# A change to a kernel

A Trainium2 kernel in Tile for eight cores. Each change is traced through the code before it is run; then its result is given, and at the end why.

## The inputs

From the reference program:

~~~python
D_MODEL = 2048
BATCH = 1
SEQ = 512
DEPTH = 1
P_DIM = 256
CONV_CH = 1024
CONV_WIDTH = 31
ATTN_HEADS = 8
ATTN_HEAD_DIM = 64
ATTN_V_DIM = 2 * ATTN_HEAD_DIM
Q_BLOCK = 128
N_BRANCHES = 2
PEER_HEADS = 8
PEER_N_KEYS = 128
PEER_N_EXPERTS = PEER_N_KEYS * PEER_N_KEYS
PEER_KEY_DIM = 256
PEER_HALF = PEER_KEY_DIM // 2
PEER_TOPK = 16
TOKEN_BLOCK = 128
LN_EPS = 1e-5
ALPHA = (2.0 * DEPTH) ** 0.25
BETA = (8.0 * DEPTH) ** -0.25
COL_CONV = 2 * CONV_CH
COL_Q = ATTN_HEADS * 2 * ATTN_HEAD_DIM
COL_K = ATTN_HEADS * 2 * ATTN_HEAD_DIM
COL_V = ATTN_HEADS * ATTN_V_DIM
COL_GATE = N_BRANCHES * D_MODEL
IN_COLS = COL_CONV + COL_Q + COL_K + COL_V + COL_GATE
SPLITS = (COL_CONV, COL_CONV + COL_Q, COL_CONV + COL_Q + COL_K, COL_CONV + COL_Q + COL_K + COL_V)
kernel_name = "hybrid_conv_diffattn_peer_deepnorm"
~~~

## The kernel

This version passes the check below.

~~~python
import math
import concourse.bass as bass
import concourse.tile as tile
from concourse import mybir
BF = mybir.dt.bfloat16
F16 = mybir.dt.float16
F32 = mybir.dt.float32
U32 = mybir.dt.uint32
ACT = mybir.ActivationFunctionType
ALU = mybir.AluOpType
AXX = mybir.AxisListType.X
GROUPS = [list(range(8))]
ALL = ("core_a", "core_b", "hbm")
ALPHA = 2.0 ** 0.25
LAM_INIT = 0.8 - 0.6 * math.exp(0.0)
EPS = 1e-5
KB = 1024
ND = 2
def input_shard_spec():
    return {
        "conv_dw_w": (None, None, None, ALL),
        "conv_dw_b": (None, ALL),
        "conv_ln_g": (None, ALL),
        "conv_ln_b": (None, ALL),
        "conv_w_out": (None, None, ALL),
        "attn_w_o": (None, None, ALL),
        "w_out": (None, None, ALL),
        "ln1_g": (None, ALL),
        "ln1_b": (None, ALL),
        "peer_w_q": (None, None, ALL),
        "peer_sub_keys": (None, ALL, None, None, None),
        "peer_v": (None, ALL, None),
        "ple_w_proj": (None, None, ALL),
        "ple_w_gate": (None, None, ALL),
        "ple_b_gate": (None, ALL),
    }
def kernel(tc, ins, outs):
    with tc.sbuf_pool(name="big", bufs=1) as big, tc.sbuf_pool(name="sm", bufs=1) as sm, \
            tc.psum_pool(name="ps", bufs=1) as psp:
        with tc.manual_schedule(engines={mybir.EngineType.SP, mybir.EngineType.PE, mybir.EngineType.Pool}):
            _emit(tc, ins, outs, big, sm, psp)
def _emit(tc, ins, outs, big, sm, psp):
    nc = tc.nc
    V, S, G, T, SY = nc.vector, nc.scalar, nc.gpsimd, nc.tensor, nc.sync
    def send(out, in_, **pat):
        with tc.collective(replica_groups=GROUPS, shared_outs=[out], sems=1) as cc:
            inc = cc.remote_dma_broadcast_einops(out, in_, remote_sem=cc.sems[0], **pat)
            cc.wait_inc(cc.sems[0], inc, acquire=[out])
    O_UT, O_W, O_A, O_B, O_C, O_E, O_US = 0, 48 * KB, 112 * KB, 128 * KB, 144 * KB, 160 * KB, 176 * KB
    def bt(shape, dt, name, off):
        return big.tile(shape, dt, name=name, offset=off)
    def mm_ps(name="mm", shape=(128, 512), dt=F32):
        return psp.tile(list(shape), dt, name=name, tag="mm", bufs=4)
    def tr_ps(shape, dt, name="tr"):
        return psp.tile(list(shape), dt, name=name, tag="tr", bufs=2)
    def sm_ps(shape, dt, name="smp"):
        return psp.tile(list(shape), dt, name=name, tag="smp", bufs=2)
    def ts(out, in0, s1, op0, s2=None, op1=ALU.bypass):
        return V.tensor_scalar(out=out, in0=in0, scalar1=s1, scalar2=s2, op0=op0, op1=op1)
    idb = sm.tile([128, 128], BF, name="idb")
    G.memset(idb[:], 0.0)
    G.affine_select(out=idb[:], in_=idb[:], compare_op=ALU.not_equal, fill=1.0, base=0, pattern=[[-1, 128]], channel_multiplier=1)
    xn = bt([128, 4, 2048], BF, "xn", O_A)
    def load_x(b):
        SY.dma_start(out=xn[:, b, :], in_=ins["x"][0, b * 128:(b + 1) * 128, :])
    load_x(0)
    load_x(1)
    pid = nc.partition_id()
    dwr = sm.tile([31, 128], BF, name="dwr")
    S.dma_start(out=dwr[:], in_=ins["conv_dw_w"][0, :, 0, :])
    vecs = sm.tile([128, 14], BF, name="vecs")
    lamv = bt([128, 4, 64], BF, "lamv", O_C + 7 * KB + 512)
    def load_small():
        for j, nm in ((0, "conv_dw_b"), (1, "conv_ln_g"), (2, "conv_ln_b"), (3, "attn_subln_g")):
            SY.dma_start(out=vecs[:, j:j + 1], in_=ins[nm][0].rearrange("(p o) -> p o", o=1))
        for j, nm in enumerate(("attn_lambda_q1", "attn_lambda_k1", "attn_lambda_q2", "attn_lambda_k2")):
            SY.dma_start(out=lamv[:, j, :], in_=ins[nm][0:1, :].to_broadcast([128, 64]))
        for br in range(2):
            SY.dma_start(
                out=vecs[:, 8 + 2 * br:10 + 2 * br],
                in_=ins["b_gate"][0, bass.ds(pid * 256 + 2048 * br, 256)].rearrange("(m p) -> p m", p=128),
            )
        for j, nm in ((4, "ln1_g"), (6, "ln1_b"), (12, "ple_b_gate")):
            SY.dma_start(out=vecs[:, j:j + 2], in_=ins[nm][0].rearrange("(m p) -> p m", p=128))
    w_in = ins["w_in"][0].rearrange("(k p) c -> p k c", p=128)
    wsl = {}
    woff = {"q": 16, "k": 20, "v": 24, "a": 28, "g": 32}
    for nm, c0 in (("a", 0), ("g", 1024), ("q", 2048), ("k", 3072), ("v", 4096)):
        t = bt([128, 16, 128], BF, "w" + nm, O_W + woff[nm] * KB)
        SY.dma_start(out=t[:], in_=w_in[:, :, bass.ds(pid * 128 + c0, 128)])
        wsl[nm] = t
        if nm == "a":
            load_x(2)
            load_x(3)
        if nm == "k":
            load_small()
    wgt = []
    for br in range(2):
        t = bt([128, 16, 256], BF, f"wgt{br}", O_W + (36 + 8 * br) * KB)
        SY.dma_start(out=t[:], in_=w_in[:, :, bass.ds(pid * 256 + (5120 + 2048 * br), 256)])
        wgt.append(t)
    def slot(i):
        return i * 4 * KB if i < 12 else O_US + (i - 12) * 4 * KB
    raw_slot = list(range(14)) + [0, 14]
    ut_slot = [14] + list(range(13)) + [1, 2]
    us_tiles = []
    def load_us(i):
        us = bt([128, 2048], BF, f"us{i}", slot(raw_slot[i]))
        SY.dma_start(out=us[:], in_=ins["peer_u"][0, bass.ds(pid * 2048 + i * 128, 128), :])
        us_tiles.append(us)
    xc = bt([128, 4, 256], BF, "xc", O_C + 4 * KB)
    SY.dma_start(out=xc[:], in_=ins["x"][0, :, bass.ds(pid * 256, 256)].rearrange("(b p) c -> p b c", p=128))
    keys = bt([128, 2, 128], BF, "keys", O_C + 7 * KB)
    SY.dma_start(out=keys[:], in_=ins["peer_sub_keys"][0, 0].rearrange("c n d -> n c d"))
    cwo = bt([128, 8, 256], BF, "cwo", O_W + 56 * KB)
    awo = bt([128, 8, 256], BF, "awo", O_W + 52 * KB)
    wout = bt([128, 16, 256], BF, "wout", O_E)
    wq = bt([128, 16, 256], BF, "wqp", O_E + 8 * KB)
    load_us(0)
    load_us(1)
    SY.dma_start(out=cwo[:], in_=ins["conv_w_out"][0].rearrange("(k p) c -> p k c", p=128))
    SY.dma_start(out=awo[:], in_=ins["attn_w_o"][0].rearrange("(k p) c -> p k c", p=128))
    load_us(2)
    SY.dma_start(out=wout[:], in_=ins["w_out"][0].rearrange("(k p) c -> p k c", p=128))
    load_us(3)
    SY.dma_start(out=wq[:], in_=ins["peer_w_q"][0].rearrange("(k p) c -> p k c", p=128))
    vslot = [5, 6, 7, 8, 0, 1, 2, 3, 12, 13, 14, 15, 4, 9, 10, 11]
    Vt = {}
    def load_v(i):
        Vt[i] = bt([128, 2048], BF, f"v{i}", O_W + vslot[i] * 4 * KB)
        SY.dma_start(out=Vt[i][:], in_=ins["peer_v"][0, i * 128:(i + 1) * 128, :])
    def late(src, us=(), vs=()):
        for i in us:
            G.tensor_copy(bt([1, 2], F16, f"gu{i}", slot(raw_slot[i]))[0:1, 0:1], src)
            load_us(i)
        for i in vs:
            G.tensor_copy(bt([1, 2], F16, f"gv{i}", O_W + vslot[i] * 4 * KB)[0:1, 0:1], src)
            load_v(i)
    idh = sm.tile([128, 128], F16, name="idh")
    V.tensor_copy(idh[:], idb[:])
    msk = sm.tile([128, 128], BF, name="msk")
    G.memset(msk[:], 0.0)
    G.affine_select(out=msk[:], in_=msk[:], compare_op=ALU.is_ge, fill=-1e30, base=0, pattern=[[-1, 128]], channel_multiplier=1)
    slt = sm.tile([1, 8], F32, name="slt")
    for h in range(8):
        G.memset(slt[0:1, h:h + 1], 2.0 ** (2 - h))
    alf = bt([1, 512], F32, "alf", O_C + 12 * KB)
    G.iota(alf[:], pattern=[[1, 512]], base=0, channel_multiplier=0, allow_small_or_imprecise_dtypes=True)
    alr = bt([1, 512], F16, "alr", O_C + 6 * KB)
    ts(alr[:], alf[:], slt[0:1, bass.ds(pid, 1)], ALU.mult)
    ones = sm.tile([1, 128], F16, name="ones")
    G.memset(ones[:], 1.0)
    e2f = sm.tile([128, 2, 2], F16, name="e2f")
    G.memset(e2f[:], 0.0)
    G.memset(e2f[:, 0, 0:1], 1.0)
    G.memset(e2f[:, 1, 1:2], 1.0)
    e2b = sm.tile([128, 2, 2], BF, name="e2b")
    V.tensor_copy(e2b[:], e2f[:])
    pari = sm.tile([16, 1], U32, name="pari")
    G.iota(pari[:], pattern=[[0, 1]], base=0, channel_multiplier=1)
    ts(pari[:], pari[:], 1, ALU.bitwise_and)
    sel2 = sm.tile([16, 2], F32, name="sel2")
    V.tensor_copy(sel2[:, 1:2], pari[:])
    ts(sel2[:, 0:1], sel2[:, 1:2], -1.0, ALU.mult, 1.0, ALU.add)
    par16 = sm.tile([128, 1], U32, name="par16")
    G.iota(par16[:], pattern=[[0, 1]], base=0, channel_multiplier=1)
    ts(par16[:], par16[:], 4, ALU.logical_shift_right, 1, ALU.bitwise_and)
    mk2 = sm.tile([128, 2], F32, name="mk2")
    V.tensor_copy(mk2[:, 1:2], par16[:])
    ts(mk2[:, 0:1], mk2[:, 1:2], -1.0, ALU.mult, 1.0, ALU.add)
    io16 = sm.tile([128, 128], F16, name="io16")
    G.iota(io16[:], pattern=[[1, 128]], base=0, channel_multiplier=0, allow_small_or_imprecise_dtypes=True)
    io8 = sm.tile([128, 128, 8], F16, name="io8")
    S.copy(io8[:], io16[:].unsqueeze(2).to_broadcast([128, 128, 8]))
    tki = bt([128, 129], U32, "tki", O_C + 8 * KB)
    G.iota(tki[:, 0:128], pattern=[[1, 128]], base=0, channel_multiplier=0)
    G.iota(tki[:, 128:129], pattern=[[0, 1]], base=0, channel_multiplier=1)
    ts(tki[:], tki[:], 1, ALU.logical_shift_right, 15, ALU.bitwise_and)
    tkf = bt([128, 129], F32, "tkf", O_C + 9 * KB)
    V.tensor_copy(tkf[:], tki[:])
    b8 = sm.tile([128, 128], F32, name="b8")
    ts(b8[:], tkf[:, 0:128], tkf[:, 128:129], ALU.is_equal, 1.0 / 2048.0, ALU.mult)
    xT = bt([128, 16, 512], BF, "xT", O_W)
    pa = mm_ps("pa")
    pg = mm_ps("pg")
    def xtr(b):
        for hf in range(2):
            p = tr_ps([128, 8, 128], BF)
            for kk in range(8):
                k = hf * 8 + kk
                T.transpose(p[:, kk, :], xn[:, b, k * 128:(k + 1) * 128], idb[:])
            dst = xT[:, hf * 8:hf * 8 + 8, b * 128:(b + 1) * 128]
            if hf == 0:
                V.tensor_copy(dst, p[:])
            else:
                S.copy(dst, p[:])
    def projx(p, w, b):
        for k in range(16):
            T.matmul(p[:, b * 128:(b + 1) * 128], lhsT=wsl[w][:, k, :], rhs=xT[:, k, b * 128:(b + 1) * 128], start=(k == 0), stop=(k == 15))
    xtr(0)
    p = sm_ps([128, 32], BF, "dwp")
    T.transpose(p[:, 0:31], dwr[:], idb[0:31, 0:31])
    dwf = sm.tile([128, 31], F32, name="dwf")
    ts(dwf[:], p[:, 0:31], 0.5, ALU.mult)
    xtr(1)
    projx(pa, "a", 0)
    projx(pa, "a", 1)
    xtr(2)
    xtr(3)
    projx(pa, "a", 2)
    projx(pa, "a", 3)
    for b in range(4):
        projx(pg, "g", b)
    diag = bt([128, 31, 128], BF, "diag", O_B)
    for w in range(31):
        ts(diag[:, w, :], idb[:], dwf[:, w:w + 1], ALU.mult)
    def proj(w, c0=0):
        p = mm_ps("pj")
        for k in range(16):
            T.matmul(p[:], lhsT=w[:, k, c0:c0 + 128], rhs=xT[:, k, :], start=(k == 0), stop=(k == 15))
        return p
    def rsqrt(out, x, n, name):
        y = sm.tile([128, n], F32, name="rsy" + name)
        t = sm.tile([128, n], F32, name="rst" + name)
        ts(t[:].bitcast(U32), x.bitcast(U32), 1, ALU.logical_shift_right)
        ts(y[:].bitcast(U32), t[:].bitcast(U32), -1.0, ALU.mult, float(0x5F3759DF), ALU.add)
        for it in range(2):
            V.tensor_mul(t[:], y[:], y[:])
            V.scalar_tensor_tensor(out=t[:], in0=t[:], scalar=-0.5, in1=x, op0=ALU.mult, op1=ALU.mult)
            V.scalar_tensor_tensor(out=out if it == 1 else y[:], in0=t[:], scalar=1.5, in1=y[:], op0=ALU.add, op1=ALU.mult)
    vf = sm.tile([128, 24], F32, name="vf")
    ls = sm.tile([128, 4], F32, name="ls")
    lt = bt([128, 2, 64], F32, "lt", O_C + 14 * KB)
    V.tensor_copy(vf[:, 0:12], vecs[:, 0:12])
    ts(vf[:, 12:14], vf[:, 1:3], 0.5, ALU.mult)
    ts(vf[:, 14:18], vf[:, 8:12], 0.5, ALU.mult)
    ts(vf[:, 18:19], vf[:, 3:4], 1.0 - LAM_INIT, ALU.mult)
    V.tensor_mul(lt[:], lamv[:, 0:4:2, :], lamv[:, 1:4:2, :])
    V.tensor_reduce(out=ls[:, 0:2], in_=lt[:], axis=AXX, op=ALU.add)
    S.activation(out=ls[:, 0:2], in_=ls[:, 0:2], func=ACT.Exp)
    V.tensor_sub(ls[:, 2:3], ls[:, 1:2], ls[:, 0:1])
    ts(ls[:, 3:4], ls[:, 2:3], -LAM_INIT, ALU.add)
    tg = bt([128, 512], F32, "tg", O_B + 8 * KB)
    S.activation(out=tg[:], in_=pg[:], func=ACT.Tanh, scale=0.5)
    hp = bt([128, 544], F16, "hp", O_B + 10 * KB)
    V.memset(hp[:, 0:30], 0.0)
    V.scalar_tensor_tensor(out=hp[:, 30:542], in0=tg[:], scalar=1.0, in1=pa[:], op0=ALU.add, op1=ALU.mult)
    pq = proj(wsl["q"])
    qT = bt([128, 512], F16, "qT", O_B + 12 * KB)
    S.copy(qT[:], pq[:])
    def stats_send(pairs, n, name, off):
        p = sm_ps([2, n], F32, "st")
        for i, (v, q) in enumerate(pairs):
            T.matmul(p[:], lhsT=e2f[:, 0, :], rhs=v, start=(i == 0), stop=False)
            T.matmul(p[:], lhsT=e2b[:, 1, :], rhs=q, start=False, stop=(i == len(pairs) - 1))
        st = bt([2, n], F32, "st" + name, off)
        V.tensor_copy(st[:], p[:])
        sg = bt([16, n], F32, "sg" + name, off + n * 4)
        send(sg[:], st[:], repeat="R p f -> S (R p) f")
        return sg
    def stats_tok(sg, nb, n, eps, name):
        p = sm_ps([128, nb, 2], F32, "tk")
        for b in range(nb):
            T.matmul(p[:, b, :], lhsT=sg[:, b * 128:(b + 1) * 128], rhs=sel2[:], start=True, stop=True)
        mv = sm.tile([128, 2, nb], F32, name="mv" + name)
        ts(mv[:].rearrange("p k b -> p b k"), p[:], 1.0 / n, ALU.mult)
        mr = sm.tile([128, 2, nb], F16, name="mr" + name)
        V.tensor_copy(mr[:, 0, :], mv[:, 0, :])
        var = sm.tile([128, nb], F32, name="var" + name)
        V.tensor_mul(var[:], mv[:, 0, :], mv[:, 0, :])
        V.tensor_sub(var[:], mv[:, 1, :], var[:])
        ts(var[:], var[:], 0.0, ALU.max, eps, ALU.add)
        rsqrt(mr[:, 1, :], var[:], nb, name)
        return mr
    def stats_bc(dst, mr, kind, nb):
        for b in range(nb):
            T.matmul(dst[:, b * 128:(b + 1) * 128], lhsT=mr[:, kind, b:b + 1].to_broadcast([128, 128]), rhs=idh[:], start=True, stop=True)
    pk = proj(wsl["k"])
    kT = bt([128, 512], F16, "kT", O_B + 13 * KB)
    S.copy(kT[:], pk[:])
    pv = proj(wsl["v"])
    vT = bt([128, 512], F16, "vT", O_B + 14 * KB)
    S.copy(vT[:], pv[:])
    fillq = []
    def fill(n):
        for _ in range(min(n, len(fillq))):
            fillq.pop(0)()
    conv = {}
    def conv_step(w):
        if w == 0:
            conv["p"] = sm_ps([128, 512], F32, "pc")
        T.matmul(conv["p"][:], lhsT=diag[:, w, :], rhs=hp[:, w:w + 512], start=(w == 0), stop=(w == 30))
        if w == 30:
            c32 = bt([128, 512], F32, "c32", O_B + 8 * KB)
            S.activation(out=c32[:], in_=conv["p"][:], func=ACT.Identity, bias=vf[:, 0:1])
            c16 = bt([128, 512], F16, "c16", O_B + 4 * KB)
            V.tensor_copy(c16[:], c32[:])
            csq = bt([128, 512], BF, "csq", O_B + 5 * KB)
            S.activation(out=csq[:], in_=c32[:], func=ACT.Square)
            conv["c"] = (c32, c16, csq)
    for w in range(31):
        fillq.append(lambda w=w: conv_step(w))
    gt = bt([128, 4, 512], F16, "gt", O_C)
    gps = {}
    def gate_step(j, k):
        br, m = j // 2, j % 2
        if k == 0:
            gps[j] = mm_ps("pj")
        T.matmul(gps[j][:], lhsT=wgt[br][:, k, m * 128:(m + 1) * 128], rhs=xT[:, k, :], start=(k == 0), stop=(k == 15))
        if k == 15:
            S.activation(out=gt[:, j, :], in_=gps[j][:], func=ACT.Tanh, scale=0.5, bias=vf[:, 14 + j:15 + j])
    for j in range(4):
        for k in range(16):
            fillq.append(lambda j=j, k=k: gate_step(j, k))
    zs = sm.tile([128, 4, 2], F32, name="zs")
    nmx = sm.tile([128, 4, 2], F32, name="nmx")
    oss = sm.tile([128, 4], F32, name="oss")
    fac = sm.tile([128, 8], F32, name="fac")
    es = {}
    def scores(b):
        L = (b + 1) * 128
        for m in range(2):
            s = mm_ps("sc")
            r0 = 64 * m
            T.matmul(s[:, 0:L], lhsT=qT[r0:r0 + 64, b * 128:(b + 1) * 128], rhs=kT[r0:r0 + 64, 0:L], start=True, stop=False)
            T.matmul(s[:, 0:L], lhsT=ones[:], rhs=alr[:, 0:L], start=False, stop=False)
            T.matmul(s[:, b * 128:L], lhsT=idb[:], rhs=msk[:], start=False, stop=True)
            V.tensor_reduce(out=nmx[:, b, m:m + 1], in_=s[:, 0:L], axis=AXX, op=ALU.max)
            ts(nmx[:, b, m:m + 1], nmx[:, b, m:m + 1], -0.125, ALU.mult)
            e = bt([128, 512], F16, f"e{b}{m}", O_C + 8 * KB + (2 * (b % 2) + m) * KB)
            S.activation(out=e[:, 0:L], in_=s[:, 0:L], func=ACT.Exp, scale=0.125, bias=nmx[:, b, m:m + 1], accum_out=zs[:, b, m:m + 1])
            es[b, m] = e
    aws = {}
    def combine(b):
        L = (b + 1) * 128
        rz = fac[:, 2 * b:2 * b + 1]
        V.reciprocal(rz, zs[:, b, 1:2])
        V.scalar_tensor_tensor(out=rz, in0=rz, scalar=zs[:, b, 0:1], in1=ls[:, 3:4], op0=ALU.mult, op1=ALU.mult)
        aw = bt([128, 512], F16, f"aw{b}", O_C + (12 + b % 2) * KB)
        V.scalar_tensor_tensor(out=aw[:, 0:L], in0=es[b, 1][:, 0:L], scalar=rz, in1=es[b, 0][:, 0:L], op0=ALU.mult, op1=ALU.add)
        p = tr_ps([128, 4, 128], F16)
        for kb in range(b + 1):
            T.transpose(p[:, kb, :], aw[:, kb * 128:(kb + 1) * 128], idh[:])
        aT = bt([128, 4, 128], F16, f"aT{b}", O_C + (14 + b % 2) * KB)
        V.tensor_copy(aT[:, 0:b + 1, :], p[:, 0:b + 1, :])
        aws[b] = aT
    def attend(b):
        for kb in range(b + 1):
            T.matmul(po[:, b * 128:(b + 1) * 128], lhsT=aws[b][:, kb, :], rhs=vn[:, kb, :], start=(kb == 0), stop=(kb == b))
    go = bt([128, 8, 512], F16, "go", O_A + 8 * KB)
    gc = bt([128, 8, 512], F16, "gc", O_A)
    scores(0)
    scores(1)
    vn = bt([128, 4, 128], F16, "vn", O_B + 15 * KB)
    p = tr_ps([128, 4, 128], F16)
    for b in range(4):
        T.transpose(p[:, b, :], vT[:, b * 128:(b + 1) * 128], idh[:])
    V.tensor_copy(vn[:], p[:])
    uts = {}
    def utr(i, act=False):
        ut = bt([128, 16, 128], BF, f"ut{i}", slot(ut_slot[i]))
        for hf in range(2):
            p = tr_ps([128, 8, 128], BF)
            for kk in range(8):
                k = hf * 8 + kk
                T.transpose(p[:, kk, :], us_tiles[i][:, k * 128:(k + 1) * 128], idb[:])
            if hf == 0 and not act:
                V.tensor_copy(ut[:, 0:8, :], p[:])
            else:
                S.copy(ut[:, hf * 8:hf * 8 + 8, :], p[:])
        uts[i] = ut
    fill(10)
    po = sm_ps([128, 512], F32, "po")
    combine(0)
    scores(2)
    fill(11)
    combine(1)
    attend(0)
    scores(3)
    fill(10)
    combine(2)
    attend(1)
    fill(6)
    c32, c16, csq = conv["c"]
    csg = stats_send([(c16[:], csq[:])], 512, "c", O_W + 60 * KB)
    late(csg[0:1, 0:1], (4, 5, 6, 7))
    combine(3)
    attend(2)
    fill(10)
    attend(3)
    osc = bt([128, 512], F32, "osc", O_B)
    r0t = sm.tile([128, 4], F32, name="r0t")
    V.reciprocal(r0t[:], zs[:, :, 0])
    for b in range(4):
        S.activation(out=osc[:, b * 128:(b + 1) * 128], in_=po[:, b * 128:(b + 1) * 128], func=ACT.Square, scale=r0t[:, b:b + 1], accum_out=oss[:, b:b + 1])
    ts(oss[:], oss[:], 1.0 / 128.0, ALU.mult, EPS, ALU.add)
    rs = sm.tile([128, 4], F32, name="rso")
    rsqrt(rs[:], oss[:], 4, "o")
    V.tensor_mul(rs[:], rs[:], r0t[:])
    on = bt([128, 4, 128], F16, "on", O_B + 2 * KB)
    V.tensor_tensor(out=on[:], in0=po[:].rearrange("p (b v) -> p b v", b=4), in1=rs[:].unsqueeze(2).to_broadcast([128, 4, 128]), op=ALU.mult)
    fill(8)
    cmr = stats_tok(csg, 4, 1024.0, EPS, "c")
    xcT = bt([128, 2, 512], BF, "xcT", O_W + 16 * KB)
    p = tr_ps([128, 2, 512], BF)
    for m in range(2):
        for b in range(4):
            T.transpose(p[:, m, b * 128:(b + 1) * 128], xc[:, b, m * 128:(m + 1) * 128], idb[:])
    nc.any.tensor_copy(xcT[:], p[:])
    fill(6)
    p = tr_ps([128, 4, 128], F16)
    for b in range(4):
        T.transpose(p[:, b, :], on[:, b, :], idh[:])
    oT = bt([128, 512], F16, "oT", O_B + 3 * KB)
    ts(oT[:], p[:].rearrange("p b v -> p (b v)"), vf[:, 18:19], ALU.mult)
    send(go[:], oT[:], repeat="R p f -> S p R f")
    cmu = mm_ps("cmu")
    crs = mm_ps("crs")
    stats_bc(cmu, cmr, 0, 4)
    stats_bc(crs, cmr, 1, 4)
    V.tensor_sub(c32[:], c32[:], cmu[:])
    V.tensor_mul(c32[:], c32[:], crs[:])
    th = bt([128, 512], F32, "th", O_B + 6 * KB)
    S.activation(out=th[:], in_=c32[:], func=ACT.Tanh, scale=vf[:, 12:13], bias=vf[:, 13:14])
    ts(c32[:], c32[:], vf[:, 12:13], ALU.mult, vf[:, 13:14], ALU.add)
    cn = bt([128, 512], F16, "cn", O_C + 14 * KB)
    V.scalar_tensor_tensor(out=cn[:], in0=th[:], scalar=1.0, in1=c32[:], op0=ALU.add, op1=ALU.mult)
    send(gc[:], cn[:], repeat="R p f -> S p R f")
    late(gc[0:1, 0, 0:1], (8, 9, 10, 11), (0,))
    keyT = sm.tile([128, 2, 128], BF, name="keyT")
    p = tr_ps([128, 2, 128], BF)
    for c in range(2):
        T.transpose(p[:, c, :], keys[:, c, :], idb[:])
    nc.any.tensor_copy(keyT[:], p[:])
    fill(64)
    def branches(h):
        t0 = 256 * h
        ps = []
        for nm, w, g in (("yc", cwo, gc), ("ya", awo, go)):
            p = mm_ps(nm, (128, 2, 256))
            for m in range(2):
                for k in range(8):
                    T.matmul(p[:, m, :], lhsT=w[:, k, m * 128:(m + 1) * 128], rhs=g[:, k, t0:t0 + 256], start=(k == 0), stop=(k == 7))
            ps.append(p)
        m0 = bt([128, 2, 256], F32, f"m0{h}", O_C + 8 * KB)
        V.scalar_tensor_tensor(out=m0[:], in0=gt[:, 0:2, t0:t0 + 256], scalar=1.0, in1=ps[0][:], op0=ALU.add, op1=ALU.mult)
        m1 = bt([128, 2, 256], F32, f"m1{h}", O_C + 10 * KB)
        V.scalar_tensor_tensor(out=m1[:], in0=gt[:, 2:4, t0:t0 + 256], scalar=1.0, in1=ps[1][:], op0=ALU.add, op1=ALU.mult)
        mx = bt([128, 2, 256], F16, f"mx{h}", O_C + (12 + h) * KB)
        V.tensor_add(mx[:], m0[:], m1[:])
        mg = bt([128, 8, 2, 256], F16, f"mg{h}", O_B + 8 * KB * h)
        send(mg[:].rearrange("p r m t -> p r (m t)"), mx[:].rearrange("p m t -> p (m t)"), repeat="R p f -> S p R f")
        return mg
    def zmm(h, mg, mid=None):
        t0 = 256 * h
        zps = mm_ps("z", (128, 2, 256))
        for m in range(2):
            if m and mid:
                mid()
            for k in range(16):
                T.matmul(zps[:, m, :], lhsT=wout[:, k, m * 128:(m + 1) * 128], rhs=mg[:, k // 2, k % 2, :], start=(k == 0), stop=(k == 15))
        z2 = bt([128, 2, 256], F32, f"z2{h}", O_W + (36 + 2 * h) * KB)
        V.scalar_tensor_tensor(out=z2[:], in0=xcT[:, :, t0:t0 + 256], scalar=2.0 * ALPHA, in1=zps[:], op0=ALU.mult, op1=ALU.add)
        z16 = bt([128, 2, 256], F16, f"z16{h}", O_W + (40 + h) * KB)
        V.tensor_copy(z16[:], z2[:])
        zq = bt([128, 2, 256], BF, f"zq{h}", O_W + (42 + h) * KB)
        S.activation(out=zq[:], in_=z2[:], func=ACT.Square)
        return z2, [(z16[:, m, :], zq[:, m, :]) for m in range(2)]
    x1T = bt([128, 16, 512], F16, "x1T", O_C)
    def norm1(h, z2, mr):
        bc = mm_ps("bc", (128, 2, 256))
        stats_bc(bc[:, 0, :], mr, 0, 2)
        stats_bc(bc[:, 1, :], mr, 1, 2)
        V.tensor_tensor(out=z2[:], in0=z2[:], in1=bc[:, 0:1, :].to_broadcast([128, 2, 256]), op=ALU.subtract)
        V.tensor_tensor(out=z2[:], in0=z2[:], in1=bc[:, 1:2, :].to_broadcast([128, 2, 256]), op=ALU.mult)
        x1c = bt([128, 2, 256], F16, f"x1c{h}", O_W + (44 + h) * KB)
        for m in range(2):
            ts(x1c[:, m, :], z2[:, m, :], vf[:, 4 + m:5 + m], ALU.mult, vf[:, 6 + m:7 + m], ALU.add)
        send(x1T[:, :, 256 * h:256 * h + 256].rearrange("p (r m) t -> p r m t", r=8), x1c[:], repeat="R p m t -> S p R m t")
    pnT = bt([128, 2, 4, 128], BF, "pnT", O_A + 3 * KB)
    eT = bt([128, 2, 512], F16, "eT", O_A + 14 * KB)
    def ple_t():
        p = tr_ps([128, 2, 4, 128], BF)
        for k in range(2):
            for b in range(4):
                T.transpose(p[:, k, b, :], pn[:, b, k * 128:(k + 1) * 128], idb[:])
        S.copy(pnT[:], p[:])
    def ple_e():
        for m in range(2):
            p = sm_ps([128, 512], F32, "e")
            for k in range(2):
                T.matmul(p[:], lhsT=pw[:, k, m * 128:(m + 1) * 128], rhs=pnT[:, k].rearrange("p b t -> p (b t)"), start=(k == 0), stop=(k == 1))
            S.mul(eT[:, m, :], p[:], 0.5)
    utr(0)
    mgA = branches(0)
    mgB = branches(1)
    pw = bt([128, 2, 256], BF, "pw", O_A + 2 * KB)
    SY.dma_start(out=pw[:], in_=ins["ple_w_proj"][0].rearrange("(k p) c -> p k c", p=128))
    pn = bt([128, 4, 256], BF, "pn", O_A)
    SY.dma_start(out=pn[:], in_=ins["p"][0, 0].rearrange("(b p) c -> p b c", p=128))
    late(mgB[0:1, 0, 0, 0:1], (12,))
    utr(1)
    z2A, zpA = zmm(0, mgA)
    utr(2)
    sgA = []
    z2B, zpB = zmm(1, mgB, lambda: sgA.append(stats_send(zpA, 256, "z0", O_W + 60 * KB)))
    late(sgA[0][0:1, 0:1], (13,), (1,))
    mrA = stats_tok(sgA[0], 2, 2048.0, 4.0 * EPS, "z0")
    utr(3, True)
    sgB = stats_send(zpB, 256, "z1", O_W + 62 * KB)
    late(sgB[0:1, 0:1], (), (2, 3))
    ple_t()
    utr(4, True)
    norm1(0, z2A, mrA)
    mrB = stats_tok(sgB, 2, 2048.0, 4.0 * EPS, "z1")
    ple_e()
    utr(5, True)
    norm1(1, z2B, mrB)
    late(x1T[0:1, 0, 511:512], (), (4,))
    load_us(14)
    load_us(15)
    for i in range(5, 12):
        load_v(i)
    utr(6, True)
    utr(7)
    Wall = bt([128, 16, 512], F16, "Wall", O_B)
    qpT = bt([128, 2, 512], F16, "qpT", O_A + 8 * KB)
    sc = bt([128, 4, 2, 128], F32, "scr", O_A)
    def qp(h):
        p = mm_ps("qp", (128, 2, 256))
        for c in range(2):
            for k in range(16):
                T.matmul(p[:, c, :], lhsT=wq[:, k, c * 128:(c + 1) * 128], rhs=x1T[:, k, 256 * h:256 * h + 256], start=(k == 0), stop=(k == 15))
        S.copy(qpT[:, :, 256 * h:256 * h + 256], p[:])
    def qs(h):
        for b in (2 * h, 2 * h + 1):
            p = sm_ps([128, 2, 128], F32, "sps")
            for c in range(2):
                T.matmul(p[:, c, :], lhsT=qpT[:, c, b * 128:(b + 1) * 128], rhs=keyT[:, c, :], start=True, stop=True)
            S.copy(sc[:, b, :, :], p[:])
    hps = {}
    NC = 128 * ND
    def hmm(i, hook=None):
        if i % 2 == 0:
            hps[i // 2] = mm_ps("h", (128, 2, 256))
        for k in range(16):
            T.matmul(hps[i // 2][:, i % 2, :], lhsT=uts[i][:, k, :], rhs=x1T[:, k, 0:NC], start=(k == 0), stop=(k == 15))
            if hook:
                hook(k)
    def hact(i):
        S.activation(out=Wall[:, i:i + 2, 0:NC], in_=hps[i // 2][:], func=ACT.Gelu_apprx_tanh)
    x1ss, x1os = {}, {}
    def own(q):
        return x1T[:, :, bass.ds(pid * 16 + q * 128, 16)]
    def own_cp(b):
        x1ss[b] = bt([128, 2, 4, 16, 2], F16, f"x1s{b}", O_A + 12 * KB + 512 * b)
        for m in range(2):
            S.copy(x1ss[b][:, m].rearrange("p n t s -> p n s t"), own(b).rearrange("p (n s m) t -> p m n s t", n=4, s=2)[:, m])
    def own_tr(b):
        p = tr_ps([128, 2, 128], F16)
        for m in range(2):
            T.transpose(p[:, m, :], x1ss[b][:, m].rearrange("p n t s -> p (n t s)"), idh[:])
        x1os[b] = bt([128, 256], F16, f"x1o{b}", slot(5) + 2 * KB + 512 * b)
        S.copy(x1os[b][:], p[:].rearrange("p m c -> p (m c)"))
    xds, x1reps = {}, {}
    def rep_cp(q):
        xds[q] = bt([128, 16, 8, 16], F16, f"xd{q}", O_E + 4 * KB * (q - 2))
        S.copy(xds[q][:], own(q).unsqueeze(2).to_broadcast([128, 16, 8, 16]))
    def rep_tr(q):
        xr = bt([128, 2048], F16, f"xr{q}", O_E + 4 * KB * q)
        for hf in range(2):
            p = tr_ps([128, 8, 128], F16)
            for kk in range(8):
                T.transpose(p[:, kk, :], xds[q][:, hf * 8 + kk].rearrange("p r t -> p (r t)"), idh[:])
            S.copy(xr[:, hf * 1024:hf * 1024 + 1024], p[:].rearrange("p k c -> p (k c)"))
        x1reps[q] = xr
    val = sm.tile([128, 4, 2, 16], F32, name="val")
    ixu = sm.tile([128, 4, 2, 16], U32, name="ixu")
    cand = bt([128, 4, 16, 16], F32, "cand", O_A + 4 * KB)
    best = sm.tile([128, 4, 16], F32, name="best")
    posu = sm.tile([128, 4, 16], U32, name="posu")
    def top16(*jobs):
        for vals, idx, src in jobs:
            V.max(out=vals[:, 0:8], in_=src)
        for vals, idx, src in jobs:
            V.max_index(out=idx[:, 0:8], in_max=vals[:, 0:8], in_values=src)
        for vals, idx, src in jobs:
            V.match_replace(out=src, in_to_replace=vals[:, 0:8], in_values=src, imm_value=-3.0e38)
        for vals, idx, src in jobs:
            V.max(out=vals[:, 8:16], in_=src)
        for vals, idx, src in jobs:
            V.max_index(out=idx[:, 8:16], in_max=vals[:, 8:16], in_values=src)
    Lts = {}
    def topk_rows(b):
        top16(*[(val[:, b, c, :], ixu[:, b, c, :], sc[:, b, c, :]) for c in range(2)])
    def topk_best(h):
        for b in (2 * h, 2 * h + 1):
            V.tensor_tensor(
                out=cand[:, b, :, :],
                in0=val[:, b, 0, :].unsqueeze(2).to_broadcast([128, 16, 16]),
                in1=val[:, b, 1, :].unsqueeze(1).to_broadcast([128, 16, 16]),
                op=ALU.add,
            )
        top16(*[(best[:, b, :], posu[:, b, :], cand[:, b, :, :].rearrange("p a c -> p (a c)")) for b in (2 * h, 2 * h + 1)])
    def topk_list(h):
        bs = slice(2 * h, 2 * h + 2)
        eb = sm.tile([128, 2, 16], F32, name=f"eb{h}")
        V.tensor_tensor(out=eb[:], in0=best[:, bs], in1=best[:, bs, 0:1].to_broadcast([128, 2, 16]), op=ALU.subtract)
        S.activation(out=eb[:], in_=eb[:], func=ACT.Exp)
        ixh = sm.tile([128, 2, 2, 16], F16, name=f"ixh{h}")
        V.tensor_copy(ixh[:], ixu[:, bs])
        pab = sm.tile([128, 2, 32], U32, name=f"pab{h}")
        pos = posu[:, bs].rearrange("p b k -> p (b k)")
        V.tensor_scalar(out=pab[:, 0, :], in0=pos, scalar1=4, scalar2=None, op0=ALU.logical_shift_right)
        V.tensor_scalar(out=pab[:, 1, :], in0=pos, scalar1=15, scalar2=None, op0=ALU.bitwise_and)
        pabh = sm.tile([128, 2, 32], F16, name=f"pabh{h}")
        V.tensor_copy(pabh[:], pab[:])
        Lt = sm.tile([128, 2, 3, 16], F16, name=f"Lt{h}")
        mks = [bt([128, 32, 16], F16, f"mk{c}{h}", O_A + (10 + c) * KB) for c in range(2)]
        for c, mk in enumerate(mks):
            V.tensor_tensor(
                out=mk[:],
                in0=pabh[:, c, :].unsqueeze(2).to_broadcast([128, 32, 16]),
                in1=io16[:, 0:16].unsqueeze(1).to_broadcast([128, 32, 16]),
                op=ALU.is_equal,
            )
        for c, mk in enumerate(mks):
            V.tensor_tensor(
                out=mk[:].rearrange("p (b k) a -> p b k a", b=2),
                in0=mk[:].rearrange("p (b k) a -> p b k a", b=2),
                in1=ixh[:, :, c, :].unsqueeze(2).to_broadcast([128, 2, 16, 16]),
                op=ALU.mult,
            )
        with nc.allow_low_precision(reason="sum of one nonzero index below 128, exact in fp16"):
            for c, mk in enumerate(mks):
                V.tensor_reduce(out=Lt[:, :, c, :], in_=mk[:].rearrange("p (b k) a -> p b k a", b=2), axis=AXX, op=ALU.add)
        gz = sm.tile([128, 2], F32, name=f"gz{h}")
        V.tensor_reduce(out=gz[:], in_=eb[:], axis=AXX, op=ALU.add)
        V.reciprocal(gz[:], gz[:])
        V.tensor_tensor(out=Lt[:, :, 2, :], in0=eb[:], in1=gz[:].unsqueeze(2).to_broadcast([128, 2, 16]), op=ALU.mult)
        Lts[h] = Lt
    Lrs = {}
    pls = {}
    def lists_pe(h):
        pls[h] = sm_ps([16, 2, 3, 128], F16, "pl")
        for bb in range(2):
            for kd in range(3):
                T.transpose(pls[h][:, bb, kd, :], Lts[h][:, bb, kd, :], idh[:])
    def lists_send(h):
        pl = pls[h]
        Ls = bt([16, 8, 3, 32], F16, f"Ls{h}", O_A + 8 * KB)
        for bb in range(2):
            V.tensor_copy(Ls[:, :, :, 16 * bb:16 * bb + 16], pl[:, bb].rearrange("p k (s t) -> p s k t", s=8))
        Lr = sm.tile([128, 3, 32], F16, name=f"Lr{h}")
        send(Lr[:].rearrange("p k t -> p (k t)"), Ls[:].rearrange("p s k t -> p s (k t)"), rearrange="R p S f -> S (R p) f")
        Lrs[h] = Lr
    Grs = [bt([128, 8, 16, 16], F16, f"Gr{q}", O_E + 4 * KB * q) for q in range(4)]
    Gss = [bt([128, 8, 16, 16], F16, f"Gs{q}", (O_A, O_A + 4 * KB, O_A, slot(10))[q]) for q in range(4)]
    Lws = {}
    ojs, ois = {}, {}
    def gb_dve(g):
        q, t0 = g // 2, 8 * (g % 4)
        Lr = Lrs[q // 2]
        oj = sm.tile([128, 128, 8], F16, name="oj", tag="oj", bufs=2)
        oi = sm.tile([128, 128, 8], F16, name="oi", tag="oi", bufs=2)
        def row(ap):
            return ap.unsqueeze(1).to_broadcast([128, 128, 8])
        wt = Lr[:, 2, t0:t0 + 8] if q < ND else Lws[q][:, t0 % 16:t0 % 16 + 8]
        V.tensor_tensor(out=oi[:], in0=io8[:], in1=row(Lr[:, 0, t0:t0 + 8]), op=ALU.is_equal)
        V.tensor_tensor(out=oi[:], in0=oi[:], in1=row(wt), op=ALU.mult)
        V.tensor_tensor(out=oj[:], in0=io8[:], in1=row(Lr[:, 1, t0:t0 + 8]), op=ALU.is_equal)
        ojs[g], ois[g] = oj, oi
    def gb_pe(t4):
        q, r4 = t4 // 4, t4 % 4
        p = sm_ps([128, 4, 128], F32, "gps")
        for u in range(4):
            v = 4 * (t4 % 2) + u
            T.matmul(p[:, u, :], lhsT=ojs[t4 // 2][:, :, v], rhs=ois[t4 // 2][:, :, v], start=True, stop=True)
        S.copy(Gss[q][:].rearrange("p s i t -> p (s i) t")[:, :, r4 * 4:r4 * 4 + 4], p[:].rearrange("p u i -> p i u"))
        if r4 == 3:
            send(Grs[q][:].rearrange("p r i t -> p r (i t)"), Gss[q][:].rearrange("p s i t -> p s (i t)"), rearrange="R p S f -> S p R f")
    def wmul(q, n=2):
        w = Wall[:, :, q * 128:(q + 1) * 128].rearrange("p i (r t) -> p i r t", r=8)
        g = Grs[q][:].rearrange("p r i t -> p i r t")
        for c in range(n):
            sl = slice(c * 16 // n, (c + 1) * 16 // n)
            if q < ND:
                V.tensor_mul(w[:, sl], w[:, sl], g[:, sl])
            elif c % 2 == 0:
                V.tensor_copy(w[:, sl], g[:, sl])
            else:
                S.copy(w[:, sl], g[:, sl])
    idxs = {}
    hgs = {}
    ugs = {}
    UG = ((0, 14, 3, 4, 6, 7, 8, 9), (0, 14, 1, 2, 6, 7, 8, 9))
    def swap16(dst, src, name, mul=None):
        tp = sm.tile([128, 32], F32, name="tp" + name, tag="tp", bufs=2)
        V.transpose(out=tp[:], in_=src[:].rearrange("p r b -> p (r b)"))
        t0 = sm.tile([128, 16], F32, name="sw" + name, tag="sw", bufs=2)
        ts(t0[:], tp[:, 0:16], mk2[:, 0:1], ALU.mult)
        V.scalar_tensor_tensor(out=dst if mul is None else t0[:], in0=tp[:, 16:32], scalar=mk2[:, 1:2], in1=t0[:], op0=ALU.mult, op1=ALU.add)
        if mul is not None:
            V.tensor_mul(dst, t0[:], mul)
    def gidx(q):
        i2 = sm.tile([128, 2, 16], F32, name=f"i2{q}", tag="i2", bufs=2)
        tq = slice(16 * (q % 2), 16 * (q % 2) + 16)
        li = Lrs[q // 2][:, 0, tq].unsqueeze(1).to_broadcast([128, 2, 16])
        lj = Lrs[q // 2][:, 1, tq].unsqueeze(1).to_broadcast([128, 2, 16])
        V.scalar_tensor_tensor(out=i2[:], in0=li, scalar=128.0, in1=lj, op0=ALU.mult, op1=ALU.add)
        idx = sm.tile([128, 16], U32, name=f"idx{q}")
        swap16(idx[:], i2, f"i{q}")
        idxs[q] = idx
        hgs[q] = sm.tile([128, 16], F32, name=f"hg{q}")
    def gather(n):
        q, k = ND + n // 16, n % 16
        ug = bt([128, 2048], BF, f"ug{n}", slot(UG[n >= 16][n % 8]))
        G.indirect_dma_start(out=ug[:], out_offset=None, in_=ins["peer_u"][0], in_offset=bass.IndirectOffsetOnAxis(ap=idxs[q][:, k:k + 1], axis=0))
        ugs[n] = ug
    def dot(n):
        q, k = ND + n // 16, n % 16
        ug = ugs[n]
        pr = ug[:].bitcast(F16)
        acc = hgs[q][:, k:k + 1]
        V.tensor_tensor(out=pr, in0=ug[:], in1=x1reps[q][:], op=ALU.mult)
        if k % 4 == 3:
            V.tensor_scalar(out=pr, in0=pr, scalar1=1.0, scalar2=0.0, op0=ALU.mult, op1=ALU.add, accum_out=acc)
        else:
            S.activation(out=pr, in_=pr, func=ACT.Identity, accum_out=acc)
    def dots_end(q):
        h2 = sm.tile([128, 2, 16], F32, name=f"h2{q}", tag="i2", bufs=2)
        for c in range(2):
            S.activation(out=h2[:, c, :], in_=hgs[q][:], func=ACT.Gelu_apprx_tanh)
        Lws[q] = sm.tile([128, 16], F16, name=f"Lw{q}")
        swap16(Lws[q][:], h2, f"h{q}", Lrs[q // 2][:, 2, 16 * (q % 2):16 * (q % 2) + 16])
    dcount = [0]
    def dots(n):
        for _ in range(n):
            d = dcount[0]
            if d == 32:
                return
            dcount[0] += 1
            dot(d)
            if 8 <= d + 6 < 32:
                gather(d + 6)
    with tc.manual_schedule(engines={mybir.EngineType.DVE, mybir.EngineType.Activation}):
        qp(0)
        hmm(0)
        qs(0)
        rep_cp(2)
        topk_rows(0)
        topk_rows(1)
        qp(1)
        hmm(1)
        rep_cp(3)
        qs(1)
        topk_best(0)
        utr(8, True)
        hmm(2)
        utr(9, True)
        topk_list(0)
        for b in range(4):
            own_cp(b)
        hmm(3)
        topk_rows(2)
        lists_pe(0)
        lists_send(0)
        late(Lrs[0][0:1, 0, 0:1], (), (12, 13, 14, 15))
        topk_rows(3)
        topk_best(1)
        utr(10, True)
        hmm(4)
        utr(14, True)
        rep_tr(2)
        hmm(5)
        utr(15, True)
        hmm(6)
        topk_list(1)
        hact(0)
        hact(2)
        hact(4)
        rep_tr(3)
        gb_dve(0)
        utr(11, True)
        hmm(7, hook=lambda k: k == 4 and lists_pe(1))
        hact(6)
        lists_send(1)
        gb_dve(1)
        def hook(k):
            if k % 8 == 7:
                gb_pe(2 * (i - 8) + k // 8)
        for i in range(8, 16):
            if i == 8:
                utr(12, True)
                gidx(2)
                for n in range(6):
                    gather(n)
            if i == 9:
                utr(13, True)
                gather(6)
            if i in (9, 10):
                gb_dve(i - 7)
            if i == 10:
                gidx(3)
                gather(7)
            hmm(i, hook=hook if i < 12 else None)
            if i % 2:
                hact(i - 1)
            if i == 11:
                dots(1)
            if i >= 12:
                own_tr(i - 12)
                if i < 15:
                    dots(2)
        wmul(0, 4)
        wmul(1)
        dots(2)
        lgs = bt([128, 256], BF, "lgs", O_A + 11 * KB)
        lbs = bt([128, 256], BF, "lbs", O_A + 11 * KB + 512)
        for t, nm in ((lgs, "ln2_g"), (lbs, "ln2_b")):
            for n in range(4):
                SY.dma_start(
                    out=t[n * 32:(n + 1) * 32, :],
                    in_=ins[nm][0, n * 512:(n + 1) * 512].rearrange("(o s f) -> o s f", o=1, s=2).to_broadcast([16, 2, 256]),
                )
        pbg = sm.tile([128, 2], F32, name="pbg")
        ts(pbg[:], vecs[:, 12:14], 0.5, ALU.mult)
        ov = outs[0][0].rearrange("(q t) d -> q t d", q=4)
        Ys, yss = {}, {}
        def ymm(b, n):
            if n == 0:
                Ys[b] = bt([128, 2048], F16, f"Y{b}", O_US + (b % 2) * 4 * KB)
                yss[b] = bt([128, 256], F16, f"ys{b}", O_A + 12 * KB + 512 * (b % 2))
            Y, ys = Ys[b], yss[b]
            p = mm_ps("y")
            for i in range(16):
                T.matmul(p[:], lhsT=Wall[:, i, b * 128:(b + 1) * 128], rhs=Vt[i][:, n * 512:(n + 1) * 512], start=(i == 0), stop=(i == 15))
            S.copy(Y[:, n * 512:n * 512 + 512], p[:])
            dst, src = ys[n * 32:(n + 1) * 32, :], Y[:, n * 512:(n + 1) * 512]
            with tc.collective(replica_groups=GROUPS, shared_outs=[dst], shared_ins=[src], sems=1) as cc:
                inc = cc.remote_dma_broadcast_einops(dst, src, remote_sem=cc.sems[0], reduce="R (S t) (s f) -> S (t s) f", sizes={"S": 8, "s": 2}, op=ALU.add)
                cc.wait_inc(cc.sems[0], inc, acquire=[dst], acquire_for_writing=[src])
        zfs, bas, x2gs, ocs = {}, {}, {}, {}
        def ln2_sum(b):
            z = bt([128, 256], F32, f"zf{b}", slot(3) + (b % 2) * KB)
            ba = sm.tile([128, 2], F32, name="ba", tag="ba", bufs=2)
            V.scalar_tensor_tensor(out=z[:], in0=x1os[b][:], scalar=ALPHA, in1=yss[b][:], op0=ALU.mult, op1=ALU.add, accum_out=ba[:, 0:1])
            zs2 = bt([128, 256], F32, f"zs2{b}", slot(3) + (2 + b % 2) * KB)
            S.activation(out=zs2[:], in_=z[:], func=ACT.Square, accum_out=ba[:, 1:2])
            p = sm_ps([128, 2], F32, "b8p")
            T.matmul(p[:], lhsT=b8[:], rhs=ba[:], start=True, stop=True)
            mv = sm.tile([128, 4], F32, name="mv2", tag="mv2", bufs=2)
            V.tensor_copy(mv[:, 0:2], p[:])
            V.scalar_tensor_tensor(out=mv[:, 2:3], in0=mv[:, 0:1], scalar=mv[:, 0:1], in1=mv[:, 1:2], op0=ALU.mult, op1=ALU.subtract, reverse1=True)
            ts(mv[:, 2:3], mv[:, 2:3], 0.0, ALU.max, EPS, ALU.add)
            rsqrt(mv[:, 3:4], mv[:, 2:3], 1, f"t{b}")
            zh = bt([128, 256], F16, f"zh{b}", slot(4) + (b % 2) * KB)
            ts(zh[:], z[:], mv[:, 0:1], ALU.subtract, mv[:, 3:4], ALU.mult)
            V.tensor_mul(zh[:], zh[:], lgs[:])
            x2 = bt([128, 256], F16, f"x2{b}", slot(4) + (b % 2) * KB + 512)
            V.tensor_add(x2[:], zh[:], lbs[:])
            zfs[b] = x2
        def x2_send(b):
            p = tr_ps([128, 2, 128], F16)
            for m in range(2):
                T.transpose(p[:, m, :], zfs[b][:, m * 128:(m + 1) * 128], idh[:])
            x2l = bt([128, 4, 2, 2, 16], F16, f"x2l{b}", slot(4) + (2 + b % 2) * KB)
            for m in range(2):
                V.tensor_copy(x2l[:, :, :, m, :].rearrange("p n s t -> p n t s"), p[:, m].rearrange("p (n t s) -> p n t s", n=4, s=2))
            x2g = bt([128, 8, 16, 16], F16, f"x2g{b}", O_E + (b % 2) * 4 * KB)
            send(x2g[:].rearrange("p r k t -> p r (k t)"), x2l[:].rearrange("p n s m t -> p (n s m t)"), repeat="R p f -> S p R f")
            x2gs[b] = x2g
        def gate2(b):
            x2g = x2gs[b]
            oc = bt([128, 2, 128], F16, f"oc{b}", slot(4) + (2 + b % 2) * KB + 512)
            for m in range(2):
                p = mm_ps("pl2", (128, 128))
                for k in range(16):
                    T.matmul(p[:], lhsT=pgw[:, k, m * 128:(m + 1) * 128], rhs=x2g[:, :, k, :], start=(k == 0), stop=(k == 15))
                tt = bt([128, 128], F32, f"tt{b}{m}", slot(5) + (b % 2) * KB + 512 * m)
                S.activation(out=tt[:], in_=p[:], func=ACT.Tanh, scale=0.5, bias=pbg[:, m:m + 1])
                V.scalar_tensor_tensor(out=tt[:], in0=tt[:], scalar=1.0, in1=eT[:, m, b * 128:(b + 1) * 128], op0=ALU.add, op1=ALU.mult)
                V.tensor_tensor(
                    out=oc[:, m].rearrange("p (r t) -> p r t", r=8),
                    in0=tt[:].rearrange("p (r t) -> p r t", r=8),
                    in1=x2g[:, :, bass.ds(pid * 2 + m, 1), :].rearrange("p r o t -> p (r o) t"),
                    op=ALU.add,
                )
            ocs[b] = oc
        def out_send(b):
            po2 = sm_ps([128, 256], F16, "po2")
            for m in range(2):
                T.transpose(po2[:, m * 128:(m + 1) * 128], ocs[b][:, m, :], idh[:])
            ob = sm.tile([128, 256], BF, name="ob", tag="ob", bufs=1)
            S.copy(ob[:], po2[:])
            og = bt([128, 8, 256], BF, f"og{b}", slot((11, 10)[b % 2]))
            send(og[:], ob[:], repeat="R p f -> S p R f")
            SY.dma_start(out=ov[b], in_=og[:].rearrange("p r f -> p (r f)"))
        def endq(q):
            dots_end(q)
            gb_dve(2 * q)
            gb_dve(2 * q + 1)
        ymm(0, 0)
        dots(3)
        ymm(0, 1)
        dots(3)
        ymm(0, 2)
        dots(1)
        endq(2)
        dots(1)
        ymm(0, 3)
        dots(2)
        for g in range(8, 12):
            gb_pe(g)
        pgw = bt([128, 16, 256], BF, "pgw", O_A)
        SY.dma_start(out=pgw[:], in_=ins["ple_w_gate"][0].rearrange("(k p) c -> p k c", p=128))
        ymm(1, 0)
        dots(3)
        ymm(1, 1)
        ln2_sum(0)
        dots(2)
        ymm(1, 2)
        x2_send(0)
        dots(3)
        ymm(1, 3)
        dots(2)
        wmul(2, 4)
        ymm(2, 0)
        dots(3)
        endq(3)
        gate2(0)
        ymm(2, 1)
        out_send(0)
        ymm(2, 2)
        for g in range(12, 16):
            gb_pe(g)
        ln2_sum(1)
        ymm(2, 3)
        x2_send(1)
        wmul(3, 4)
        ymm(3, 0)
        gate2(1)
        ymm(3, 1)
        ln2_sum(2)
        out_send(1)
        ymm(3, 2)
        x2_send(2)
        ymm(3, 3)
        gate2(2)
        out_send(2)
        ln2_sum(3)
        x2_send(3)
        gate2(3)
        out_send(3)
~~~

## The check

Each version is built for the chip and then run in the instruction-level simulator with its race detector on. The run must end, and the outputs must be finite and agree with the reference within bounds. A version can fail by a data race, a semaphore race, a deadlock, NaN or inf, wrong values, a read of memory that it has not written, or a refusal by the build. The simulator fills memory that was never written with NaN and refuses most reads of bytes that still belong to an earlier tile. Tile gives a tile its slot at its first write; tiles of one tag take their slots in the order in which the code first writes them, while other ready work may be reordered; a deadlock over slots is found when the kernel is built.

## Change 1, to the kernel above

~~~diff
--- before.py
+++ after.py
@@ -426,7 +426,7 @@
     cn = bt([128, 512], F16, "cn", O_C + 14 * KB)
     V.scalar_tensor_tensor(out=cn[:], in0=th[:], scalar=1.0, in1=c32[:], op0=ALU.add, op1=ALU.mult)
     send(gc[:], cn[:], repeat="R p f -> S p R f")
-    late(gc[0:1, 0, 0:1], (8, 9, 10, 11), (0,))
+    late(gc[0:1, 0, 0:1], (8, 9, 10, 11))
     keyT = sm.tile([128, 2, 128], BF, name="keyT")
     p = tr_ps([128, 2, 128], BF)
     for c in range(2):
@@ -516,13 +516,12 @@
     ple_e()
     utr(5, True)
     norm1(1, z2B, mrB)
-    late(x1T[0:1, 0, 511:512], (), (4,))
+    late(x1T[0:1, 0, 511:512], (), (0,))
+    for i in range(4, 11):
+        load_v(i)
     load_us(14)
     load_us(15)
-    for i in range(5, 12):
-        load_v(i)
-    utr(6, True)
-    utr(7)
+    utr(6)
     Wall = bt([128, 16, 512], F16, "Wall", O_B)
     qpT = bt([128, 2, 512], F16, "qpT", O_A + 8 * KB)
     sc = bt([128, 4, 2, 128], F32, "scr", O_A)
@@ -723,7 +722,7 @@
         pr = ug[:].bitcast(F16)
         acc = hgs[q][:, k:k + 1]
         V.tensor_tensor(out=pr, in0=ug[:], in1=x1reps[q][:], op=ALU.mult)
-        if k % 4 == 3:
+        if n in (1, 3, 5, 7) or n % 4 == 3:
             V.tensor_scalar(out=pr, in0=pr, scalar1=1.0, scalar2=0.0, op0=ALU.mult, op1=ALU.add, accum_out=acc)
         else:
             S.activation(out=pr, in_=pr, func=ACT.Identity, accum_out=acc)
@@ -745,6 +744,7 @@
                 gather(d + 6)
     with tc.manual_schedule(engines={mybir.EngineType.DVE, mybir.EngineType.Activation}):
         qp(0)
+        utr(7)
         hmm(0)
         qs(0)
         rep_cp(2)
@@ -765,7 +765,7 @@
         topk_rows(2)
         lists_pe(0)
         lists_send(0)
-        late(Lrs[0][0:1, 0, 0:1], (), (12, 13, 14, 15))
+        late(Lrs[0][0:1, 0, 0:1], (), (11, 12, 13, 14, 15))
         topk_rows(3)
         topk_best(1)
         utr(10, True)
@@ -776,25 +776,24 @@
         utr(15, True)
         hmm(6)
         topk_list(1)
+        lists_pe(1)
+        lists_send(1)
         hact(0)
+        gb_dve(0)
+        utr(11)
         hact(2)
+        hmm(7)
         hact(4)
-        rep_tr(3)
-        gb_dve(0)
-        utr(11, True)
-        hmm(7, hook=lambda k: k == 4 and lists_pe(1))
-        hact(6)
-        lists_send(1)
         gb_dve(1)
+        gidx(2)
+        for n in range(6):
+            gather(n)
         def hook(k):
             if k % 8 == 7:
                 gb_pe(2 * (i - 8) + k // 8)
         for i in range(8, 16):
             if i == 8:
                 utr(12, True)
-                gidx(2)
-                for n in range(6):
-                    gather(n)
             if i == 9:
                 utr(13, True)
                 gather(6)
@@ -803,18 +802,21 @@
             if i == 10:
                 gidx(3)
                 gather(7)
+                rep_tr(3)
             hmm(i, hook=hook if i < 12 else None)
             if i % 2:
-                hact(i - 1)
+                hact(i - 1 if i > 7 else i)
+            if i == 8:
+                hact(6)
             if i == 11:
+                dots(2)
+            if 12 <= i < 15:
                 dots(1)
-            if i >= 12:
-                own_tr(i - 12)
-                if i < 15:
-                    dots(2)
         wmul(0, 4)
         wmul(1)
-        dots(2)
+        for b in range(4):
+            own_tr(b)
+        dots(1)
         lgs = bt([128, 256], BF, "lgs", O_A + 11 * KB)
         lbs = bt([128, 256], BF, "lbs", O_A + 11 * KB + 512)
         for t, nm in ((lgs, "ln2_g"), (lbs, "ln2_b")):
@@ -826,15 +828,18 @@
         pbg = sm.tile([128, 2], F32, name="pbg")
         ts(pbg[:], vecs[:, 12:14], 0.5, ALU.mult)
         ov = outs[0][0].rearrange("(q t) d -> q t d", q=4)
-        Ys, yss = {}, {}
+        Ys, yss, yps = {}, {}, []
         def ymm(b, n):
             if n == 0:
                 Ys[b] = bt([128, 2048], F16, f"Y{b}", O_US + (b % 2) * 4 * KB)
                 yss[b] = bt([128, 256], F16, f"ys{b}", O_A + 12 * KB + 512 * (b % 2))
-            Y, ys = Ys[b], yss[b]
             p = mm_ps("y")
             for i in range(16):
                 T.matmul(p[:], lhsT=Wall[:, i, b * 128:(b + 1) * 128], rhs=Vt[i][:, n * 512:(n + 1) * 512], start=(i == 0), stop=(i == 15))
+            yps.append((b, n, p))
+        def yout():
+            b, n, p = yps.pop(0)
+            Y, ys = Ys[b], yss[b]
             S.copy(Y[:, n * 512:n * 512 + 512], p[:])
             dst, src = ys[n * 32:(n + 1) * 32, :], Y[:, n * 512:(n + 1) * 512]
             with tc.collective(replica_groups=GROUPS, shared_outs=[dst], shared_ins=[src], sems=1) as cc:
@@ -904,48 +909,64 @@
         dots(3)
         ymm(0, 1)
         dots(3)
+        yout()
         ymm(0, 2)
+        dots(3)
+        yout()
         dots(1)
         endq(2)
-        dots(1)
         ymm(0, 3)
         dots(2)
+        yout()
         for g in range(8, 12):
             gb_pe(g)
         pgw = bt([128, 16, 256], BF, "pgw", O_A)
         SY.dma_start(out=pgw[:], in_=ins["ple_w_gate"][0].rearrange("(k p) c -> p k c", p=128))
         ymm(1, 0)
+        dots(2)
+        yout()
+        dots(1)
+        ymm(1, 1)
         dots(3)
-        ymm(1, 1)
+        yout()
+        ymm(1, 2)
         ln2_sum(0)
         dots(2)
-        ymm(1, 2)
+        yout()
+        ymm(1, 3)
+        dots(3)
+        wmul(2, 4)
         x2_send(0)
-        dots(3)
-        ymm(1, 3)
+        yout()
+        ymm(2, 0)
         dots(2)
-        wmul(2, 4)
-        ymm(2, 0)
-        dots(3)
+        yout()
         endq(3)
+        ymm(2, 1)
         gate2(0)
-        ymm(2, 1)
-        out_send(0)
+        yout()
         ymm(2, 2)
         for g in range(12, 16):
             gb_pe(g)
+        out_send(0)
         ln2_sum(1)
+        yout()
         ymm(2, 3)
         x2_send(1)
         wmul(3, 4)
+        yout()
         ymm(3, 0)
+        yout()
         gate2(1)
         ymm(3, 1)
         ln2_sum(2)
+        yout()
         out_send(1)
         ymm(3, 2)
         x2_send(2)
+        yout()
         ymm(3, 3)
+        yout()
         gate2(2)
         out_send(2)
         ln2_sum(3)
~~~

### Trace

1. The diff, in its order.
 - `late(gc…)` drops v0.
 - After `norm1(1, …)`, `late(x1T…)` gates v0. Then come `load_v` 4..10, then us14 and us15. `utr(7)` leaves this place.
 - `dot`: the choice between DVE and ACT for the sum changes.
 - `utr(7)` goes between `qp(0)` and `hmm(0)`.
 - `late(Lrs[0]…)` gains v11.
 - `lists_pe(1)` and `lists_send(1)` move up, before `hact(0)`. `utr(11)` loses its True. `gidx(2)` and gathers 0..5 move before the loop.
 - `rep_tr(3)` moves to i == 10, and `hact(6)` to i == 8. The `dots` counts in the loop change, and `own_tr` moves after it.
 - `ymm` now only pushes to `yps`. `yout()` pops one entry, copies PSUM to `Y` and sends the reduction.
 - The tail is reordered, with new `dots` and `yout` placements.

2. Weights. `vslot` puts v0 at O_W+20 KB (old wk), v4 at O_W+0 (xT), v10 at O_W+56 KB (cwo) and v11 at O_W+60 KB (the stats tiles). Is v4 written before the xT readers end? SP order is manual, so v4 follows v0, whose load follows the Pool copy that reads x1T. Tile also orders the reuse after the xT readers. v11 now follows `Lrs[0]`, and the last reader of `sgB` is `stats_tok` for mrB. No fault here.

3. us14 is in slot 0 (ut1, read by `hmm(1)`), and us15 in slot 14 (ut0, read by `hmm(0)`). SP holds them until those matmuls. Before the change v5..11 stood behind them; now v4..10 stand in front. `hmm(0)` and `hmm(1)` need ut0 and ut1, already transposed, and no V tile, so no cycle forms. `utr(7)` writes slot 6 (us6, consumed by `utr(6)`) before `hmm(7)`.

4. The mm tag, 4 buffers. h0..h3 are first written in `hmm(0)`, (2), (4), (6). h4 at `hmm(8)` needs h0 released, and `hact(0)` stands earlier on ACT. `hact(6)` at i == 8 reads h3 after `hmm(7)`. The expression `i - 1 if i > 7 else i` is always i − 1, so 8, 10, 12 and 14 follow. All eight activations remain.

5. `rep_tr(3)` at i == 10 reads xd3 at O_E+4 KB, where Gr1 lands. Gr1 is sent by `gb_pe(7)`, the last hook of i == 11, after those transposes in PE order. xr3 at O_E+12 KB exists before the first q = 3 dot, n = 16. Gr0 replaces xd2, read by `rep_tr(2)` earlier. Order holds.

6. Gathers. n = 0..5 before the loop, 6 at i == 9, 7 at i == 10, then `gather(d + 6)` for d ≥ 2. Gather 8 reuses slot 0, freed by `dot(0)`. Gather 31 comes from d = 25. Each is written before its dot. Slot 9 of n = 7 held ut10, read by `hmm(10)`. Tile makes the gather wait for that read, and nothing before `hmm(10)` on PE needs gather 7. Does `rep_tr(3)`, in front of `hmm(10)`, need it? It reads xds only, so this closes.

7. Are all 32 dots issued before `endq(3)`? The running total of `dcount`:
 - i == 11: 2. i = 12, 13, 14: 1 each, total 5. After `own_tr`: 6.
 - After ymm(0,0): 9. After (0,1): 12. After (0,2): 3 + 1, total 16, so `endq(2)` has its 16 columns.
 - After (0,3): 18. After (1,0): 2 + 1, total 21. After (1,1): 24. After (1,2): 26. After (1,3): 29. After (2,0): 31.
 - `endq(3)` follows, and no later `dots` exists.
 The old code counts 1+6+2+3+3+1+1+2+3+2+3+2+3 = 32. The new total is 31: `dot(31)`, q = 3, k = 15, never runs.

8. Consequence. `hgs[3]` is its own tile `hg3`, [128, 16], written only through `acc = hgs[q][:, k:k + 1]`. Column 15 has no writer. `dots_end(3)` runs `S.activation(out=h2[:, c, :], in_=hgs[q][:], …)` over all 16 columns, so it reads 128 never-written words. These would be NaN. It holds on every schedule.

9. Does every pushed y tile get a `yout`? Calls to `ymm`: 4 × 4 = 16. `yout` calls, with the tile popped: after (0,1) pops (0,0); after (0,2) pops (0,1); after (0,3) pops (0,2); after (1,0) pops (0,3); after (1,1) pops (1,0); after (1,2) pops (1,1); after (1,3) pops (1,2); after (2,0) pops (1,3); after (2,1) pops (2,0); after (2,2) pops (2,1); after (2,3) pops (2,2); after (3,0) pops (2,3); after (3,1) pops (3,0); after (3,2) pops (3,1); after (3,3) pops (3,2). That is 15. Tile (3,3) stays in `yps`.
 The hunk header −904,48 +909,64 matches 26 added and 10 removed lines, so no `yout` is hidden inside it.

10. Consequence. `ln2_sum(3)` reads `in1=yss[b][:]`, all 128 partitions, but `yss[3]` partitions 96..127 are written only by the n = 3 reduction, which is missing. `yss[3]` shares O_A+12 KB+512 with `yss[1]`, so those bytes are never written under this name. This is a second unwritten read, later than step 8.

11. Other places.
 - `ln2_sum(0)`, (1) and (2) come after the 6th, 10th and 13th calls' neighbours: four, eight and twelve youts stand in front of them, as each needs.
 - At most two y tiles are pending, and `gate2` adds mm tiles that its own ACT reads release, so four buffers suffice.
 - ACT reads y from PSUM and writes fp16 in SBUF, which is legal; the Trainium skill's PSUM page lets ScalarE read PSUM at any dtype.
 - `dot` on DVE uses the same `tensor_scalar` with an accumulator as before.

12. Weighing. The movements of loads, gathers and PSUM tiles close. Two counts do not: 31 of 32 dots and 15 of 16 youts. Both are certain on every schedule, and the dot one is met first, as a read of a column of `hg3` that nothing writes. It may be reported as NaN, but its nature is a read of unwritten memory, and the yss read is of the same kind. The forecast is failure by an unwritten read.

Verdict before the run: it reads memory that it has not written, or goes out of bounds (chance of passing: 3 in 100).

### Result

The version read memory that it had not written, or went out of bounds.

~~~text
concourse.bass_interp.WorkerFailure: Worker process crashed during simulation: 2 (exit code 1), 3 (exit code 1), 4 (exit code 1), 5 (exit code 1), 8 (exit code 1)
Worker 2 raised RuntimeError: Attempt to read data for sbuf tensor hg3_2146 (id: 266) accessed memory that's partially uninitialized
(The other workers' errors are in this exception's `raised`, and on stderr.)
~~~

## Trying a fix

Steps 7 and 8 found it: Worker 2's `hg3_2146` (id 266) is `hgs[3]`, "partially uninitialized" because 31 of 32 dots precede `endq(3)`. Raising the last `dots(2)` supplies `dot(31)`. Step 9's missing sixteenth `yout()` is the same slip and is mended before `ln2_sum(3)`.

~~~diff
--- before.py
+++ after.py
@@ -940,5 +940,5 @@
         yout()
         ymm(2, 0)
-        dots(2)
+        dots(3)
         yout()
         endq(3)
@@ -967,4 +967,5 @@
         yout()
         ymm(3, 3)
+        yout()
         yout()
         gate2(2)
~~~

The dots now total 32 before `endq(3)`, and `gather(31)` was already issued by d = 25, so every column of `hg3` is written. Sixteen `yout` calls meet sixteen `ymm` calls, so all of `yss[3]` is written before `ln2_sum(3)`. No new tile or space is needed. The remaining risk is a race or an ordering fault in the rearranged loads and sends that the first stop hid; the recount finds none. Chance of passing: 87 in 100.

The patched version passed the check.

The run confirms that the patched version passes; it was not run on a chip. By the code both edits are a cure: 32 dots stand before `endq(3)` and all 16 reductions before `ln2_sum(3)`. Neither edit was run alone. Nothing of the change is given up, though (3, 2) and (3, 3) are now drained together. By the count of 32, the missing dot could also go at an earlier `dots` call; no such version was run.

## Why change 1 failed

The message gives the rule: an activation's read of a float32 tile that includes bytes no instruction wrote is refused. In the kernel before the change the calls of `dots` sum to 32, the last `dots(3)` standing just before `endq(3)`, and each `ymm` sent its own reduction.

A chip would be harmed by the code itself: stale bytes would pass through `Gelu_apprx_tanh` into `Lws[3]`.

The trace in hindsight. The forecast was right, and steps 7 and 8 decided it.

Step 11 is false in "come after the 6th, 10th and 13th calls' neighbours: four, eight and twelve youts stand in front of them": `ln2_sum(0)`, (1) and (2) stand after the 5th, 9th and 12th `yout()`, so five, nine and twelve are in front, and the 6th, 10th and 13th come later. Each still has the four, eight or twelve that it needs.

The second fault, in steps 9 and 10, is real by count and is gone from the patched version, which has 16 `yout()` calls. That it fails alone was not run.

To carry over. When calls to a counter-driven helper such as `dots(n)`, or pushes and pops such as those of `yps`, are redistributed, add up all the calls again up to each consumer that reads the whole result, here 32 before `endq(3)` and 16 pops for 16 pushes.
